# A change to a kernel

A Trainium2 kernel in Tile for eight cores. Each change is traced through the code before it is run; then its result is given, and at the end why.

## The reference

~~~python
import math
import jax, jax.numpy as jnp
from jax import lax
import numpy as np
D_MODEL = 1024
BATCH = 1
SEQ = 1024
DEPTH = 1
CHUNK = 64
D_MIX = D_MODEL
SB_HEADS = 8
SB_HEAD_DIM = 64
D_SB = SB_HEADS * SB_HEAD_DIM
CONV_GROUPS = 8
D_CONV = D_MIX - D_SB
CONV_WIDTH = 3
Q_BLOCK = 128
D_IN_PROJ = 3 * D_SB + 3 * D_CONV
PEER_HEADS = 8
N_KEYS = 128
N_EXPERTS = N_KEYS * N_KEYS
D_KEY = 256
D_HALF = D_KEY // 2
TOPK_HALF = 16
TOPK = 16
TOKEN_BLOCK = 128
EPS = 1e-6
kernel_name = "hymba_stickbreak_shortconv_peer_block"
def _rmsnorm(x, g):
    x32 = x.astype(jnp.float32)
    inv = lax.rsqrt(jnp.mean(x32 * x32, axis=-1, keepdims=True) + EPS)
    return (x32 * inv).astype(x.dtype) * g
def _stick_breaking(q, k, v):
    seq = q.shape[2]
    scale = 1.0 / math.sqrt(q.shape[-1])
    outs = []
    for i in range(seq // Q_BLOCK):
        q0 = i * Q_BLOCK
        kv_len = q0 + Q_BLOCK
        qb = q[:, :, q0:kv_len].astype(jnp.float32)
        kb = k[:, :, :kv_len].astype(jnp.float32)
        vb = v[:, :, :kv_len]
        z = jnp.einsum('bhqd,bhkd->bhqk', qb, kb) * scale
        t_pos = q0 + jnp.arange(Q_BLOCK)
        s_pos = jnp.arange(kv_len)
        mask = s_pos[None, :] < t_pos[:, None]
        log_beta = jax.nn.log_sigmoid(z)
        log_1m = jnp.where(mask, jax.nn.log_sigmoid(-z), 0.0)
        log_stick = lax.cumsum(log_1m, axis=3, reverse=True) - log_1m
        a = jnp.where(mask, jnp.exp(log_beta + log_stick), 0.0)
        outs.append(jnp.einsum('bhqk,bhkd->bhqd', a.astype(vb.dtype), vb))
    return jnp.concatenate(outs, axis=2)
def _short_conv(xc, b_gate, c_gate, conv_w):
    seq = xc.shape[1]
    u = c_gate * xc
    up = jnp.pad(u, ((0, 0), (CONV_WIDTH - 1, 0), (0, 0)))
    y = sum(conv_w[w] * up[:, w:w + seq] for w in range(CONV_WIDTH))
    return b_gate * y
def _peer(h, w_q, sub_keys, expert_u, expert_v):
    bsz, seq, d = h.shape
    tok = h.reshape(bsz * seq, d)
    q = (tok @ w_q).reshape(-1, PEER_HEADS, D_KEY)
    q1, q2 = q[..., :D_HALF], q[..., D_HALF:]
    s1 = jnp.einsum('thd,kd->thk', q1, sub_keys[0]).astype(jnp.float32)
    s2 = jnp.einsum('thd,kd->thk', q2, sub_keys[1]).astype(jnp.float32)
    v1, i1 = lax.top_k(s1, TOPK_HALF)
    v2, i2 = lax.top_k(s2, TOPK_HALF)
    cand_s = (v1[..., :, None] + v2[..., None, :]).reshape(-1, PEER_HEADS, TOPK_HALF * TOPK_HALF)
    cand_i = (i1[..., :, None] * N_KEYS + i2[..., None, :]).reshape(-1, PEER_HEADS, TOPK_HALF * TOPK_HALF)
    top_s, pos = lax.top_k(cand_s, TOPK)
    idx = jnp.take_along_axis(cand_i, pos, axis=-1)
    gate = jax.nn.softmax(top_s, axis=-1).astype(h.dtype)
    n_blk = tok.shape[0] // TOKEN_BLOCK
    xb = tok.reshape(n_blk, TOKEN_BLOCK, d)
    ib = idx.reshape(n_blk, TOKEN_BLOCK, PEER_HEADS, TOPK)
    gb = gate.reshape(n_blk, TOKEN_BLOCK, PEER_HEADS, TOPK)
    def block_fn(args):
        xt, it, gt = args
        u = expert_u[it]
        vv = expert_v[it]
        act = jax.nn.gelu(jnp.einsum('thkd,td->thk', u, xt), approximate=False)
        return jnp.einsum('thk,thkd->td', gt * act, vv)
    out = lax.map(block_fn, (xb, ib, gb))
    return out.reshape(bsz, seq, d)
def setup_float32(seed: int = 0) -> dict:
    key = jax.random.key(0)
    ks = jax.random.split(key, 16)
    f32 = jnp.float32
    def gain(k, n):
        return (1.0 + 0.02 * jax.random.normal(k, (DEPTH, n))).astype(f32)
    return {
        "x": jax.random.normal(ks[0], (BATCH, SEQ, D_MODEL), f32),
        "norm1_g": gain(ks[1], D_MODEL),
        "w_in": jax.random.normal(ks[2], (DEPTH, D_MODEL, D_IN_PROJ), f32) * D_MODEL ** -0.5,
        "q_norm_g": gain(ks[3], SB_HEAD_DIM),
        "k_norm_g": gain(ks[4], SB_HEAD_DIM),
        "conv_w": jax.random.normal(ks[5], (DEPTH, CONV_WIDTH, D_CONV), f32) * CONV_WIDTH ** -0.5,
        "sb_out_g": gain(ks[6], D_SB),
        "conv_out_g": gain(ks[7], D_CONV),
        "w_out": jax.random.normal(ks[8], (DEPTH, D_MIX, D_MODEL), f32) * D_MIX ** -0.5,
        "norm2_g": gain(ks[9], D_MODEL),
        "peer_w_q": jax.random.normal(ks[10], (DEPTH, D_MODEL, PEER_HEADS * D_KEY), f32) * D_MODEL ** -0.5,
        "peer_sub_keys": jax.random.normal(ks[11], (DEPTH, 2, N_KEYS, D_HALF), f32) * D_HALF ** -0.5,
        "peer_u": jax.random.normal(ks[12], (DEPTH, N_EXPERTS, D_MODEL), f32) * D_MODEL ** -0.5,
        "peer_v": jax.random.normal(ks[13], (DEPTH, N_EXPERTS, D_MODEL), f32) * 0.5,
    }
def reference_float32(x, norm1_g, w_in, q_norm_g, k_norm_g, conv_w, sb_out_g, conv_out_g,
              w_out, norm2_g, peer_w_q, peer_sub_keys, peer_u, peer_v):
    bsz, seq, _ = x.shape
    for l in range(DEPTH):
        h = _rmsnorm(x, norm1_g[l])
        proj = h @ w_in[l]
        q, k, v, xc, b_gate, c_gate = jnp.split(
            proj, [D_SB, 2 * D_SB, 3 * D_SB, 3 * D_SB + D_CONV, 3 * D_SB + 2 * D_CONV], axis=-1)
        q = _rmsnorm(q.reshape(bsz, seq, SB_HEADS, SB_HEAD_DIM), q_norm_g[l]).transpose(0, 2, 1, 3)
        k = _rmsnorm(k.reshape(bsz, seq, SB_HEADS, SB_HEAD_DIM), k_norm_g[l]).transpose(0, 2, 1, 3)
        v = v.reshape(bsz, seq, SB_HEADS, SB_HEAD_DIM).transpose(0, 2, 1, 3)
        sb = _stick_breaking(q, k, v).transpose(0, 2, 1, 3).reshape(bsz, seq, D_SB)
        cv = _short_conv(xc, b_gate, c_gate, conv_w[l])
        mixed = jnp.concatenate([_rmsnorm(sb, sb_out_g[l]), _rmsnorm(cv, conv_out_g[l])], axis=-1)
        x = x + mixed @ w_out[l]
        h2 = _rmsnorm(x, norm2_g[l])
        x = x + _peer(h2, peer_w_q[l], peer_sub_keys[l], peer_u[l], peer_v[l])
    return x
_drawn_inputs = setup_float32
def setup_float32(seed=0):
    import zlib
    import numpy as np
    out = dict(_drawn_inputs(seed))
    spreads = {}
    factors = {'q_norm_g': 11.161,
     'k_norm_g': 15.521,
     'conv_out_g': 2.81,
     'sb_out_g': 5.178,
     'norm2_g': 3.55}
    for name, (base, spread) in spreads.items():
        noise = np.random.default_rng([zlib.crc32(name.encode()), seed]).standard_normal(out[name].shape)
        drawn = base * np.exp(spread * noise) if base else spread * noise
        out[name] = __import__('jax').numpy.asarray(drawn.astype(out[name].dtype))
    for name, factor in factors.items():
        out[name] = (out[name] * factor).astype(out[name].dtype)
    return out
def setup_inputs():
    return {k: jnp.asarray(v).astype(jnp.bfloat16) for k, v in setup_float32(0).items()}
def reference(**inputs):
    out = reference_float32(**{k: v.astype(jnp.float32) for k, v in inputs.items()})
    return jax.tree.map(lambda v: v.astype(jnp.bfloat16), out)
~~~

## The kernel

This version passes the check below. Lines that stand in the diff are not repeated here, as marked.

~~~python
from concourse import mybir, bass
AF = mybir.ActivationFunctionType
OP = mybir.AluOpType
AX = mybir.AxisListType
BF = mybir.dt.bfloat16
F16 = mybir.dt.float16
F32 = mybir.dt.float32
I32 = mybir.dt.int32
GROUPS = [list(range(8))]
EPS = 1e-6
KB = 1024
# ... lines 12 to 17 stand in the diff
def kernel(tc, ins, outs):
    nc = tc.nc
    pid = nc.sync.partition_id()
# ... lines 21 to 26 stand in the diff
    with big_cm as big, nrm_cm as nrm, ps_cm as psp:
        def bt(shape, dt, off, name):
            return big.tile(shape, dt, name=name, offset=off)
        turn = {}
# ... lines 31 to 96 stand in the diff
        segs = []
        off = 0
        for a in range(8):
            nb = 16 // (a + 1)
            segs.append((a, off, nb))
            nc.gpsimd.iota(iotc[:, off:off + nb], pattern=[[1, nb]], base=a * 16, channel_multiplier=0)
            off += nb
# ... lines 104 to 265 stand in the diff
            enc = bt([128, 4, 2, 128], I32, 146 * KB, "enc")
            cand = bt([128, 4, 50], F32, 150 * KB, "cand")
            ra = bt([128, 4, 16, 16], BF, 151 * KB, "ra")
            rb = bt([128, 4, 16, 16], F32, 153 * KB, "rb")
            tmp = bt([128, 2, 128], F32, 157 * KB, "tmp")
            for m in range(2):
                qp = ps(name="qp")
                for d in range(8):
                    nc.tensor.matmul(qp[:], wq[:, d, m * 128:(m + 1) * 128], h2T[h][:, :, d, :], start=(d == 0), stop=(d == 7))
                nc.scalar.copy(qT[:, m, :], qp[:])
            vv = nrm.tile([128, 4, 2, 16], F32, name="vv")
            for t in range(4):
                spx = ps([128, 2, 128], F32, "spx")
                for j in range(2):
                    nc.tensor.matmul(spx[:, j, :], qT[:, j, t * 128:(t + 1) * 128], kT[:, j, :], start=True, stop=True)
                nc.vector.scalar_tensor_tensor(enc[:, t], spx[:].bitcast(I32), -128,
                                               iot[:].unsqueeze(1).to_broadcast([128, 2, 128]),
                                               op0=OP.bitwise_and, op1=OP.bitwise_or)
                for j in range(2):
                    ev = enc[:, t, j, :].bitcast(F32)
                    nc.vector.max(vv[:, t, j, 0:8], ev)
                    nc.vector.match_replace(tmp[:, j, :], vv[:, t, j, 0:8], ev, -3.0e38)
                    nc.vector.max(vv[:, t, j, 8:16], tmp[:, j, :])
            ii = nrm.tile([128, 4, 2, 16], I32, name="ii")
            nc.vector.tensor_scalar(ii[:], vv[:].bitcast(I32), 127, None, op0=OP.bitwise_and)
            ib = nrm.tile([128, 4, 2, 16], BF, name="ib")
            nc.vector.tensor_copy(ib[:], ii[:])
            for a, o, nb in segs:
                nc.vector.tensor_tensor(cand[:, :, o:o + nb], vv[:, :, 0, a:a + 1].to_broadcast([128, 4, nb]),
                                        vv[:, :, 1, 0:nb], op=OP.add)
            nc.vector.tensor_tensor(cand[:, :, tail_off:tail_off + 8], vv[:, :, 0, 8:16],
                                    vv[:, :, 1, 0:1].to_broadcast([128, 4, 8]), op=OP.add)
            ci = cand[:].bitcast(I32)
            nc.vector.scalar_tensor_tensor(ci, ci, -256, iotc[:].unsqueeze(1).to_broadcast([128, 4, 50]),
                                           op0=OP.bitwise_and, op1=OP.bitwise_or)
            top = nrm.tile([128, 4, 16], F32, name="top")
            for t in range(4):
                nc.vector.max(top[:, t, 0:8], cand[:, t, :])
                nc.vector.match_replace(tmp[:, 0, 0:50], top[:, t, 0:8], cand[:, t, :], -3.0e38)
                nc.vector.max(top[:, t, 8:16], tmp[:, 0, 0:50])
            pk = nrm.tile([128, 3, 4, 16], F32, name="pk")
            pos = nrm.tile([128, 4, 16], I32, name="pos")
            posb = nrm.tile([128, 4, 16], BF, name="posb")
            for j in range(2):
                if j == 0:
                    nc.vector.tensor_scalar(pos[:], top[:].bitcast(I32), 240, 4, op0=OP.bitwise_and, op1=OP.logical_shift_right)
                else:
                    nc.vector.tensor_scalar(pos[:], top[:].bitcast(I32), 15, None, op0=OP.bitwise_and)
                nc.vector.tensor_copy(posb[:], pos[:])
                for t in range(4):
                    nc.vector.tensor_tensor(ra[:, t], posb[:, t].unsqueeze(1).to_broadcast([128, 16, 16]),
                                            iotm[:, 0:16, :], op=OP.is_equal)
                    nc.vector.tensor_tensor(rb[:, t], ra[:, t], ib[:, t, j, :].unsqueeze(2).to_broadcast([128, 16, 16]), op=OP.mult)
                    nc.vector.tensor_reduce(out=pk[:, j, t, :], in_=rb[:, t].rearrange("p a k -> p k a"), axis=AX.X, op=OP.add)
            ex = nrm.tile([128, 4, 16], F32, name="ex")
            sm = nrm.tile([128, 4], F32, name="sm")
            nc.vector.tensor_tensor(ex[:], top[:], top[:, :, 0:1].to_broadcast([128, 4, 16]), op=OP.subtract)
            nc.scalar.activation(ex[:], ex[:], AF.Exp)
            nc.vector.tensor_reduce(out=sm[:], in_=ex[:], axis=AX.X, op=OP.add)
            nc.vector.reciprocal(sm[:], sm[:])
            nc.vector.tensor_tensor(pk[:, 2], ex[:], sm[:].unsqueeze(2).to_broadcast([128, 4, 16]), op=OP.mult)
            pr = bt([16, 8, 3, TO], F32, 146 * KB, "prsend")
            for j in range(3):
                pp = ps([16, 512], F32, "pp")
                for t in range(4):
                    nc.tensor.transpose(pp[:, t * 128:(t + 1) * 128], pk[:, j, t, :], idf[:])
                nc.scalar.copy(pr[:, :, j, :], pp[:].rearrange("k (s t) -> k s t", s=8))
            po = nrm.tile([128, 3, TO], F32, name="po")
            bcast(po[:], pr[:], rearrange="R k S j t -> S (R k) j t")
            pb = nrm.tile([128, 3, TO], BF, name="pb")
            nc.vector.tensor_copy(pb[:], po[:])
            return pb
        Gr = [bt([128, 8, 16, TO], BF, (128 + 16 * h) * KB, f"Gr{h}") for h in range(NH)]
        def gates(h, pb):
            Gs = bt([128, 8, 16, TO], BF, 112 * KB, "Gs")
            gv = Gs[:].rearrange("p c i t -> p t (c i)")
            for c in range(TO // 16):
                ts = slice(c * 16, c * 16 + 16)
                A = bt([128, 128, 16], BF, (160 + 8 * (c % 2)) * KB, "ohA")
                B = bt([128, 128, 16], BF, (164 + 8 * (c % 2)) * KB, "ohB")
                nc.vector.tensor_tensor(A[:], iotm[:], pb[:, 0, ts].unsqueeze(1).to_broadcast([128, 128, 16]), op=OP.is_equal)
                nc.vector.tensor_tensor(B[:], iotm[:], pb[:, 1, ts].unsqueeze(1).to_broadcast([128, 128, 16]), op=OP.is_equal)
                nc.vector.tensor_tensor(B[:], B[:], pb[:, 2, ts].unsqueeze(1).to_broadcast([128, 128, 16]), op=OP.mult)
                for t4 in range(4):
                    g = ps([128, 4, 128], F32, "g")
                    for i in range(4):
                        t = t4 * 4 + i
# ... lines 353 to 407 stand in the diff
~~~

## The check

Each version is built for the chip and then run in the instruction-level simulator with its race detector on. The run must end, and the outputs must be finite and agree with the reference within bounds. A version can fail by a data race, a semaphore race, a deadlock, NaN or inf, wrong values, a read of memory that it has not written, or a refusal by the build. The simulator fills memory that was never written with NaN and refuses most reads of bytes that still belong to an earlier tile. Tile gives a tile its slot at its first write; tiles of one tag take their slots in the order in which the code first writes them, while other ready work may be reordered; a deadlock over slots is found when the kernel is built. The race detector takes semaphore waits and drains, with what follows from them, as order. Queue order serves between TensorE's matmuls and transposes, except in the row-tile case below; on another engine it does not order a compute instruction's write after an earlier compute instruction's read, whatever the distance. It also counts as data races, when nothing orders them, two engines on one PSUM bank and 32-partition quadrant, reads included; two matmuls from different row tiles of one tiling mode into one bank and quadrant; and two Pool instructions in which different Q7 cores both read or both write the same 16 partitions, the cores being counted from each operand's start partition. A wait on an engine's compute instruction covers its earlier compute instructions. Most reads of SBUF or PSUM bytes last written under another tensor's name are refused, padding included.

## Change 1, to the kernel above

~~~diff
--- before.py
+++ after.py
@@ -12,6 +12,7 @@
 NH = 2
 TH = 512
 TO = 64
+BIG = 1.0e30
 def input_shard_spec():
     cores = ("core_a", "core_b", "hbm")
     return {"peer_u": (None, cores, None), "peer_v": (None, cores, None)}
@@ -21,6 +22,7 @@
     pida = nc.scalar.partition_id()
     x = ins["x"][0]
     out = outs[0][0]
+    E = mybir.EngineType
     big_cm = tc.sbuf_pool(name="big", bufs=1)
     nrm_cm = tc.sbuf_pool(name="nrm", bufs=1)
     ps_cm = tc.psum_pool(name="ps", bufs=8)
@@ -31,66 +33,75 @@
         def rt(shape, dt, offs, name):
             turn[name] = turn.get(name, -1) + 1
             return bt(shape, dt, offs[turn[name] % len(offs)], name)
-        def ps(shape=(128, 512), dt=F32, name="b"):
-            return psp.tile(list(shape), dt, name=name, tag="b")
+        def ps(shape=(128, 512), dt=F32, name="b", tag="b"):
+            return psp.tile(list(shape), dt, name=name, tag=tag, bufs=3 if tag == "u" else 5)
         def bcast(dst, src, **kw):
             with tc.collective(replica_groups=GROUPS, shared_outs=[dst], sems=1) as cc:
                 (r,) = cc.sems
                 inc = cc.remote_dma_broadcast_einops(dst, src, remote_sem=r, **kw)
                 cc.wait_inc(r, inc, acquire=[dst])
-        xT = bt([128, 8, 1024], BF, 112 * KB, "xT")
+        def rsqrt(dst, src, scale, tmp):
+            t, a = tmp
+            nc.vector.tensor_scalar(t, src, scale, EPS, op0=OP.mult, op1=OP.add)
+            nc.vector.tensor_scalar(a.bitcast(I32), t.bitcast(I32), 1, None, op0=OP.logical_shift_right)
+            nc.vector.tensor_scalar(dst.bitcast(I32), a.bitcast(I32), -1.0, float(0x5F375A86), op0=OP.mult, op1=OP.add)
+            for _ in range(3):
+                nc.vector.tensor_tensor(a, dst, dst, op=OP.mult)
+                nc.vector.scalar_tensor_tensor(a, a, -0.5, t, op0=OP.mult, op1=OP.mult)
+                nc.vector.scalar_tensor_tensor(dst, a, 1.5, dst, op0=OP.add, op1=OP.mult)
+        g1t = nrm.tile([8, 128], BF, name="g1t")
+        nc.scalar.dma_start(out=g1t[:], in_=ins["norm1_g"][0].rearrange("(a p) -> a p", p=128))
+        xT = [bt([128, 1024], BF, (112 + 2 * d) * KB, f"xT{d}") for d in range(8)]
+        wraw = [bt([128, 2, 6, 64], BF, int(144 + 1.5 * d) * KB, f"wraw{d}") for d in range(0, 8, 2)]
+        wi = ins["w_in"][0].rearrange("(a p) (g c) -> p a g c", p=128, g=6)
         for d in range(8):
-            nc.sync.dma_start_transpose(out=xT[:, d, :], in_=x[:, d * 128:(d + 1) * 128])
-        gt = nrm.tile([20, 128], BF, name="gt")
+            nc.sync.dma_start_transpose(out=xT[d][:], in_=x[:, d * 128:(d + 1) * 128])
+            nc.scalar.dma_start(out=wraw[d // 2][:, d % 2], in_=wi[:, d, :, bass.ds(pida * 64, 64)])
+        gt = nrm.tile([28, 128], BF, name="gt")
         nc.gpsimd.memset(gt[:], 0.0)
-        nc.scalar.dma_start(out=gt[0:8, :], in_=ins["norm1_g"][0].rearrange("(a p) -> a p", p=128))
+        nc.scalar.dma_start(out=gt[0:8, :], in_=ins["norm2_g"][0].rearrange("(a p) -> a p", p=128))
         nc.scalar.dma_start(out=gt[8:16, 0:64], in_=ins["sb_out_g"][0].rearrange("(a p) -> a p", p=64))
         nc.scalar.dma_start(out=gt[8:16, 64:128], in_=ins["conv_out_g"][0].rearrange("(a p) -> a p", p=64))
         nc.scalar.dma_start(out=gt[16:17, 0:64], in_=ins["q_norm_g"][:, :])
         nc.scalar.dma_start(out=gt[16:17, 64:128], in_=ins["k_norm_g"][:, :])
         nc.scalar.dma_start(out=gt[17:20, 64:128], in_=ins["conv_w"][0][:, bass.ds(pida * 64, 64)])
-        wraw = bt([128, 8, 6, 64], BF, 128 * KB, "wraw")
-        wi = ins["w_in"][0].rearrange("(a p) (g c) -> p a g c", p=128, g=6)
-        for d in range(8):
-            nc.scalar.dma_start(out=wraw[:, d], in_=wi[:, d, :, bass.ds(pida * 64, 64)])
         kT = nrm.tile([128, 2, 128], BF, name="keysT")
         for j in range(2):
             nc.sync.dma_start_transpose(out=kT[:, j, :], in_=ins["peer_sub_keys"][0, j])
-        UT = bt([128, 8, 2048], BF, 0, "UT")
-        for d in range(8):
-            nc.sync.dma_start_transpose(out=UT[:, d, :], in_=ins["peer_u"][0][:, d * 128:(d + 1) * 128])
+        xoT = []
+        for h in range(NH):
+            t = bt([128, 8, TO], BF, (144 + h) * KB, f"xoT{h}")
+            for d in range(8):
+                nc.scalar.dma_start(out=t[:, d, :], in_=xT[d][:, bass.ds(pida * TO + h * TH, TO)])
+            xoT.append(t)
         wout = bt([128, 8, 1024], BF, 32 * KB, "wout")
         for half in range(2):
             nc.sync.dma_start(out=wout[half * 64:half * 64 + 64],
                               in_=ins["w_out"][0][half * 512:(half + 1) * 512, :].rearrange("(r p) d -> p r d", p=64))
-        g2b = bt([TO, 1024], BF, 152 * KB, "g2b")
-        nc.sync.dma_start(out=g2b[:], in_=ins["norm2_g"][0].partition_broadcast(TO))
-        xo = []
-        for h in range(NH):
-            t = bt([TO, 1024], BF, (140 + 2 * h) * KB, f"xo{h}")
-            nc.sync.dma_start(out=t[:], in_=x[bass.ds(pid * TO + h * TH, TO), :])
-            xo.append(t)
+        UT = [bt([128, 8, 1024], BF, 16 * KB * e, f"UT{e}") for e in range(2)]
+        def load_u(e):
+            for d in range(8):
+                nc.sync.dma_start_transpose(out=UT[e][:, d, :],
+                                            in_=ins["peer_u"][0][e * 1024:(e + 1) * 1024, d * 128:(d + 1) * 128])
+        load_u(0)
         wq = nrm.tile([128, 8, 256], BF, name="wq")
         nc.sync.dma_start(out=wq[:], in_=ins["peer_w_q"][0].rearrange("(a p) c -> p a c", p=128)[:, :, bass.ds(pid * 256, 256)])
         ones = nrm.tile([128, 128], BF, name="ones")
         nc.vector.memset(ones[:], 1.0)
-        zeros = nrm.tile([128, 128], BF, name="zeros")
-        nc.vector.memset(zeros[:], 0.0)
         blk = nrm.tile([128, 128], BF, name="blk")
         nc.vector.memset(blk[:], 0.0)
         nc.vector.memset(blk[0:64, 0:64], 1.0)
         nc.vector.memset(blk[64:128, 64:128], 1.0)
-        tri = nrm.tile([128, 128], BF, name="tri")
-        nc.gpsimd.affine_select(out=tri[:], in_=ones[:], pattern=[[-1, 128]], base=0,
-                                channel_multiplier=1, compare_op=OP.is_gt, fill=0.0)
-        msk = nrm.tile([128, 128], BF, name="msk")
-        nc.gpsimd.affine_select(out=msk[:], in_=ones[:], pattern=[[1, 128]], base=0,
-                                channel_multiplier=-1, compare_op=OP.is_gt, fill=0.0)
         idb = nrm.tile([128, 128], BF, name="idb")
         nc.gpsimd.affine_select(out=idb[:], in_=ones[:], pattern=[[1, 128]], base=0,
                                 channel_multiplier=-1, compare_op=OP.is_equal, fill=0.0)
+        tri = nrm.tile([128, 128], BF, name="tri")
+        nc.gpsimd.affine_select(out=tri[:], in_=ones[:], pattern=[[-1, 128]], base=0,
+                                channel_multiplier=1, compare_op=OP.is_ge, fill=0.0)
+        hid = nrm.tile([128, 128], BF, name="hid")
+        nc.gpsimd.tensor_scalar(hid[:], tri[:], BIG, None, op0=OP.mult)
         idf = nrm.tile([128, 128], F32, name="idf")
-        nc.vector.tensor_copy(idf[:], idb[:])
+        nc.gpsimd.tensor_copy(idf[:], idb[:])
         iot = nrm.tile([128, 128], I32, name="iot")
         nc.gpsimd.iota(iot[:], pattern=[[1, 128]], base=0, channel_multiplier=0)
         iotc = nrm.tile([128, 50], I32, name="iotc")
@@ -104,162 +115,184 @@
         nc.gpsimd.iota(iotc[:, off:off + 8], pattern=[[16, 8]], base=8 * 16, channel_multiplier=0)
         tail_off = off
         iotm = nrm.tile([128, 128, 16], BF, name="iotm")
-        nc.vector.tensor_copy(iotm[:], iot[:].unsqueeze(2).to_broadcast([128, 128, 16]))
-        sel = nrm.tile([128, 4, 64], BF, name="sel")
-        nc.vector.memset(sel[:], 0.0)
-        for m in range(4):
-            nc.vector.tensor_reduce(out=sel[:, m, 16 * m:16 * m + 16],
-                                    in_=idb[:].rearrange("p (r i) -> p i r", i=16), axis=AX.X, op=OP.max)
-        gp = ps([128, 20], BF, "gp")
-        nc.tensor.transpose(gp[:], gt[:], idb[0:20, 0:20])
-        gc = nrm.tile([128, 20], F32, name="gc")
+        nc.gpsimd.tensor_copy(iotm[:], iot[:].unsqueeze(2).to_broadcast([128, 128, 16]))
+        sel = nrm.tile([128, 4, 128], BF, name="sel")
+        nc.gpsimd.memset(sel[:], 0.0)
+        def fill_sel():
+            nc.vector.tensor_reduce(out=sel[:, 0, 0:16], in_=idb[:].rearrange("p (r i) -> p i r", i=16), axis=AX.X, op=OP.max)
+            for m in range(1, 4):
+                nc.vector.tensor_copy(sel[:, m, 32 * m:32 * m + 16], sel[:, 0, 0:16])
+        epsc = nrm.tile([128, 1], F32, name="epsc")
+        nc.vector.memset(epsc[:], EPS)
+        eps2 = nrm.tile([128, 1], F32, name="eps2")
+        nc.vector.memset(eps2[:], EPS * EPS)
+        g1p = ps([128, 8], BF, "g1p", "u")
+        nc.tensor.transpose(g1p[:], g1t[:], idb[0:8, 0:8])
+        g1c = nrm.tile([128, 8], F32, name="g1c")
+        nc.vector.tensor_copy(g1c[:], g1p[:])
+        N2 = [slice(0, 512), slice(512, 1024)]
+        pj = [[ps(name=f"pj{g}{n}", tag="b" if n == 0 else "u") for n in range(2)] for g in range(3)]
+        sx = [ps(name=f"sx{n}") for n in range(2)]
+        for d in range(8):
+            wg = rt([128, 384], F16, [156 * KB, 157 * KB, 158 * KB], "wg")
+            nc.vector.tensor_scalar(wg[:], wraw[d // 2][:, d % 2].rearrange("p g c -> p (g c)"), g1c[:, d:d + 1], None, op0=OP.mult)
+            sq = rt([128, 1024], BF, [160 * KB, 162 * KB, 164 * KB], "sqx")
+            nc.vector.tensor_tensor(sq[:], xT[d][:], xT[d][:], op=OP.mult)
+            for g in range(3):
+                for n in range(2):
+                    nc.tensor.matmul(pj[g][n][:], wg[:, g * 128:(g + 1) * 128], xT[d][:, N2[n]],
+                                     start=(d == 0), stop=(d == 7))
+            for n in range(2):
+                nc.tensor.matmul(sx[n][:], ones[:], sq[:, N2[n]], start=(d == 0), stop=(d == 7))
+        gp = ps([128, 28], BF, "gp")
+        nc.tensor.transpose(gp[:], gt[:], idb[0:28, 0:28])
+        gc = nrm.tile([128, 28], F32, name="gc")
         nc.vector.tensor_copy(gc[:], gp[:])
         gqk = nrm.tile([128, 1], F32, name="gqk")
         nc.vector.tensor_scalar(gqk[0:64], gc[0:64, 16:17], 0.125, None, op0=OP.mult)
-        nc.vector.tensor_copy(gqk[64:128], gc[64:128, 16:17])
-        wg = bt([128, 8, 384], F16, 134 * KB, "wg")
-        for d in range(8):
-            nc.vector.tensor_scalar(wg[:, d, :], wraw[:, d].rearrange("p g c -> p (g c)"), gc[:, d:d + 1], None, op0=OP.mult)
-        pj = [[ps(name=f"pj{g}{n}") for n in range(2)] for g in range(3)]
-        sx = [ps(name=f"sx{n}") for n in range(2)]
-        for d in range(8):
-            sq = rt([128, 1024], BF, [144 * KB, 146 * KB], "sqx")
-            nc.vector.tensor_tensor(sq[:], xT[:, d, :], xT[:, d, :], op=OP.mult)
-            for g in range(3):
-                for n in range(2):
-                    nc.tensor.matmul(pj[g][n][:], wg[:, d, g * 128:(g + 1) * 128], xT[:, d, n * 512:(n + 1) * 512],
-                                     start=(d == 0), stop=(d == 7))
-            for n in range(2):
-                nc.tensor.matmul(sx[n][:], ones[:], sq[:, n * 512:(n + 1) * 512], start=(d == 0), stop=(d == 7))
-        N2 = [slice(0, 512), slice(512, 1024)]
-        inv = bt([128, 1024], F32, 80 * KB, "inv")
-        inv2 = bt([128, 1024], F32, 84 * KB, "inv2")
-        e2 = bt([128, 1024], F32, 88 * KB, "e2")
-        tq = bt([128, 1024], F32, 92 * KB, "tq")
-        xcs = bt([128, 1024], F32, 96 * KB, "xcs")
-        uu = bt([128, 1024], F32, 100 * KB, "uu")
-        yy = bt([128, 1024], F32, 104 * KB, "yy")
-        bs = bt([128, 1024], F32, 108 * KB, "bs")
-        epsc = nrm.tile([128, 1], F32, name="epsc")
-        nc.vector.memset(epsc[:], EPS)
-        qkT = bt([64, 2, 1024], F16, 154 * KB, "qkT")
+        nc.vector.tensor_scalar(gqk[64:128], gc[64:128, 16:17], -1.0, None, op0=OP.mult)
+        qT, kN, vs, inv, mixed = [], [], [], [], []
+        H = slice(64, 128)
         for n in range(2):
-            s = N2[n]
-            sqk = rt([128, 512], BF, [148 * KB, 149 * KB], "sqk")
+            o4 = 48 * KB + 8 * KB * n
+            sqk = bt([128, 512], BF, (182 + n) * KB, f"sqk{n}")
             nc.scalar.activation(sqk[:], pj[0][n][:], AF.Square)
-            sk = ps(name="sk")
+            e2 = bt([128, 512], F32, o4, f"e2{n}")
+            nc.scalar.activation(e2[:], sx[n][:], AF.Identity, scale=EPS / 1024, bias=eps2[:])
+            iv = bt([128, 512], F32, o4 + 2 * KB, f"inv{n}")
+            nc.scalar.activation(iv[:], sx[n][:], AF.Sqrt, scale=1.0 / 1024, bias=epsc[:])
+            sk = ps(name="sk", tag="b")
             nc.tensor.matmul(sk[:], blk[:], sqk[:], start=True, stop=True)
-            nc.vector.tensor_scalar(e2[:, s], sx[n][:], EPS / 1024, EPS * EPS, op0=OP.mult, op1=OP.add)
-            nc.vector.scalar_tensor_tensor(tq[:, s], sk[:], 1.0 / 64, e2[:, s], op0=OP.mult, op1=OP.add)
-            nc.scalar.activation(tq[:, s], tq[:, s], AF.Ln)
-            nc.scalar.activation(tq[:, s], tq[:, s], AF.Exp, scale=-0.5)
-            nc.vector.scalar_tensor_tensor(qkT[:, 0, s], pj[0][n][0:64], gqk[0:64], tq[0:64, s], op0=OP.mult, op1=OP.mult)
-            nc.vector.scalar_tensor_tensor(qkT[:, 1, s], pj[0][n][64:128], gqk[64:128], tq[64:128, s], op0=OP.mult, op1=OP.mult)
-            nc.scalar.activation(inv[:, s], sx[n][:], AF.Ln, scale=1.0 / 1024, bias=epsc[:])
-            nc.scalar.activation(inv2[:, s], inv[:, s], AF.Exp, scale=-1.0)
-            nc.scalar.activation(inv[:, s], inv[:, s], AF.Exp, scale=-0.5)
-        vT = bt([64, 1024], BF, 150 * KB, "vT")
-        vs = nrm.tile([128, 8, 64], BF, name="vs")
-        for n in range(2):
-            nc.vector.tensor_tensor(vT[:, N2[n]], pj[1][n][0:64], inv[0:64, N2[n]], op=OP.mult)
-        vp = ps([128, 8, 64], BF, "vp")
-        for j in range(8):
-            nc.tensor.transpose(vp[:, j, :], vT[:, j * 128:(j + 1) * 128], idb[0:64, 0:64])
-        nc.vector.tensor_copy(vs[:], vp[:])
-        mixed = [nrm.tile([128, TH], BF, name=f"mixed{h}") for h in range(NH)]
-        def conv():
-            H = slice(64, 128)
-            for n in range(2):
-                s = N2[n]
-                nc.vector.tensor_tensor(xcs[H, s], pj[1][n][H], inv2[H, s], op=OP.mult)
-                nc.vector.tensor_tensor(uu[H, s], pj[2][n][H], xcs[H, s], op=OP.mult)
-                nc.vector.tensor_tensor(bs[H, s], pj[2][n][0:64], inv[0:64, s], op=OP.mult)
-            nc.vector.tensor_scalar(yy[H, :], uu[H, :], gc[H, 19:20], None, op0=OP.mult)
-            nc.vector.scalar_tensor_tensor(yy[H, 1:1024], uu[H, 0:1023], gc[H, 18:19], yy[H, 1:1024], op0=OP.mult, op1=OP.add)
-            nc.vector.scalar_tensor_tensor(yy[H, 2:1024], uu[H, 0:1022], gc[H, 17:18], yy[H, 2:1024], op0=OP.mult, op1=OP.add)
-            for h in range(NH):
-                nc.vector.tensor_tensor(mixed[h][H, :], yy[H, N2[h]], bs[H, N2[h]], op=OP.mult)
-        l2 = bt([128, 8, 512], F32, 160 * KB, "l2")
+            tq = bt([128, 512], F32, o4 + 4 * KB, f"tq{n}")
+            nc.vector.scalar_tensor_tensor(tq[:], sk[:], 1.0 / 64, e2[:], op0=OP.mult, op1=OP.add)
+            nc.scalar.activation(tq[:], tq[:], AF.Sqrt)
+            nc.vector.reciprocal(iv[:], iv[:])
+            nc.vector.reciprocal(tq[:], tq[:])
+            q = bt([64, 512], F16, (176 + n) * KB, f"qT{n}")
+            k = bt([64, 512], F16, (178 + n) * KB, f"kN{n}")
+            nc.vector.scalar_tensor_tensor(k[:], pj[0][n][64:128], gqk[64:128], tq[64:128], op0=OP.mult, op1=OP.mult)
+            nc.vector.scalar_tensor_tensor(q[:], pj[0][n][0:64], gqk[0:64], tq[0:64], op0=OP.mult, op1=OP.mult)
+            vT = bt([64, 512], BF, (180 + n) * KB, f"vT{n}")
+            nc.vector.tensor_tensor(vT[:], pj[1][n][0:64], iv[0:64], op=OP.mult)
+            vp = ps([128, 4, 64], BF, "vp")
+            for j in range(4):
+                nc.tensor.transpose(vp[:, j, :], vT[:, j * 128:(j + 1) * 128], idb[0:64, 0:64])
+            v = bt([128, 4, 64], BF, 116 * KB + 512 * n, f"vs{n}")
+            nc.scalar.copy(v[:], vp[:])
+            qT.append(q); kN.append(k); vs.append(v); inv.append(iv)
+            mixed.append(bt([128, TH], BF, (114 + n) * KB, f"mixed{n}"))
+        uu = [bt([128, 514], F32, 160 * KB + 2112 * n, f"uu{n}") for n in range(2)]
+        def conv(n):
+            o4 = 164 * KB + 512 + 4 * KB * n
+            xcs = bt([128, 512], F32, o4, f"xcs{n}")
+            bs = bt([128, 512], F32, o4 + 2 * KB, f"bs{n}")
+            u = uu[n]
+            nc.vector.tensor_tensor(xcs[H], pj[1][n][H], inv[n][H], op=OP.mult)
+            nc.vector.tensor_tensor(xcs[H], xcs[H], inv[n][H], op=OP.mult)
+            nc.vector.tensor_tensor(u[H, 2:514], pj[2][n][H], xcs[H], op=OP.mult)
+            nc.vector.tensor_tensor(bs[H], pj[2][n][0:64], inv[n][0:64], op=OP.mult)
+            if n == 0:
+                nc.gpsimd.memset(u[H, 0:2], 0.0)
+            else:
+                nc.gpsimd.tensor_copy(u[H, 0:2], uu[0][H, 512:514])
+            y = xcs
+            nc.gpsimd.tensor_scalar(y[H], u[H, 2:514], gc[H, 19:20], None, op0=OP.mult)
+            for w in (1, 0):
+                tp = bt([128, 512], F32, (150 + 2 * w) * KB, f"tap{n}{w}")
+                nc.gpsimd.tensor_scalar(tp[H], u[H, w:512 + w], gc[H, 17 + w:18 + w], None, op0=OP.mult)
+                nc.gpsimd.tensor_tensor(y[H], y[H], tp[H], op=OP.add)
+            nc.gpsimd.tensor_tensor(mixed[n][H, :], y[H], bs[H], op=OP.mult)
+        l2 = [bt([128, 512], F32, (96 + 2 * j) * KB, f"l2{j}") for j in range(8)]
         def attention(q):
             nj = 4 * q + 4
-            t1 = 512 * (q + 1)
             S = None
+            Cs = {}
             cols = {}
             for j in range(nj - 1, -1, -1):
-                lo = max(512 * q, 128 * j)
-                N = t1 - lo
-                c0 = lo - 512 * q
+                c0 = max(0, 128 * j - 512 * q)
+                N = 512 - c0
                 cols[j] = (c0, N)
-                z = ps(name="z")
-                nc.tensor.matmul(z[:, :N], qkT[:, 1, j * 128:(j + 1) * 128], qkT[:, 0, lo:t1], start=True, stop=True)
-                sp = rt([128, 512], BF, [80 * KB, 81 * KB, 82 * KB], "sp")
-                nc.scalar.activation(sp[:, c0:512], z[:, :N], AF.Softplus)
-                nc.scalar.activation(l2[:, j, c0:512], z[:, :N], AF.Softplus, scale=-1.0)
-                if j >= 4 * q:
-                    nc.vector.tensor_tensor(sp[:, c0:c0 + 128], sp[:, c0:c0 + 128], msk[:], op=OP.mult)
+                diag = j >= 4 * q
+                kj = kN[j // 4][:, (j % 4) * 128:(j % 4) * 128 + 128]
+                z = ps(name="z", tag="u" if q == 0 else "b")
+                nc.tensor.matmul(z[:, :N], kj, qT[q][:, c0:512], start=True, stop=not diag)
+                if diag:
+                    nc.tensor.matmul(z[:, 0:128], idb[:], hid[:], start=False, stop=True)
+                sp = rt([128, 512], F16, [128 * KB, 129 * KB, 130 * KB], "sp")
+                nc.scalar.activation(sp[:, c0:512], z[:, :N], AF.Softplus, scale=-1.0)
                 C = ps(name="C")
-                nc.tensor.matmul(C[:, :N], tri[:], sp[:, c0:512], start=True, stop=(S is None))
+                nc.tensor.matmul(C[:, :N], kj, qT[q][:, c0:512], start=True, stop=False)
+                if diag:
+                    nc.tensor.matmul(C[:, 0:128], idb[:], hid[:], start=False, stop=False)
+                nc.tensor.matmul(C[:, :N], tri[:], sp[:, c0:512], start=False, stop=(S is None))
                 if S is not None:
                     nc.tensor.matmul(C[:, c0p - c0:N], ones[:], S[:, c0p:512], start=False, stop=True)
-                nc.vector.tensor_tensor(l2[:, j, c0:512], l2[:, j, c0:512], C[:, :N], op=OP.add)
+                if q == 0:
+                    Cs[j] = C[:, :N]
+                else:
+                    nc.vector.tensor_copy(l2[j][:, :N], C[:, :N])
+                    Cs[j] = l2[j][:, :N]
                 if j > 0:
+                    S2 = rt([128, 512], BF, [131 * KB, 132 * KB, 133 * KB], "S")
                     if S is None:
-                        S = sp
+                        nc.vector.tensor_copy(S2[:, c0:512], sp[:, c0:512])
                     else:
-                        S2 = rt([128, 512], BF, [83 * KB, 84 * KB, 85 * KB], "S")
                         if c0p > c0:
                             nc.vector.tensor_copy(S2[:, c0:c0p], sp[:, c0:c0p])
                         nc.vector.tensor_tensor(S2[:, c0p:512], sp[:, c0p:512], S[:, c0p:512], op=OP.add)
-                        S = S2
+                    S = S2
                     c0p = c0
-            o = ps(name="o")
-            nc.tensor.matmul(o[0:64, :], zeros[:, 0:64], vs[:].rearrange("p a b -> p (a b)"), start=True, stop=False)
-            for j in range(nj - 1, -1, -1):
+            o = ps(name="o", tag="u" if q == 0 else "b")
+            for j in range(nj):
                 c0, N = cols[j]
-                a = rt([128, 512], BF, [86 * KB, 87 * KB, 88 * KB], "a")
-                nc.scalar.activation(a[:, c0:512], l2[:, j, c0:512], AF.Exp, scale=-1.0)
-                if j >= 4 * q:
-                    nc.vector.tensor_tensor(a[:, c0:c0 + 128], a[:, c0:c0 + 128], msk[:], op=OP.mult)
-                nc.tensor.matmul(o[0:64, c0:512], vs[:, j, :], a[:, c0:512], start=False, stop=(j == 0))
+                a = rt([128, 512], BF, [134 * KB, 135 * KB, 136 * KB], "a")
+                nc.scalar.activation(a[:, c0:512], Cs[j], AF.Exp, scale=-1.0)
+                nc.tensor.matmul(o[0:64, c0:512], vs[j // 4][:, j % 4, :], a[:, c0:512], start=(j == 0), stop=(j == nj - 1))
             nc.vector.tensor_copy(mixed[q][0:64, :], o[0:64, :])
-        gout_done = []
         def scale_wout():
             for r in range(8):
-                nc.vector.tensor_scalar(wout[:, r, :].bitcast(F16), wout[:, r, :], gc[:, 8 + r:9 + r], None, op0=OP.mult) \
-                    if False else nc.vector.tensor_scalar(wout[:, r, :], wout[:, r, :], gc[:, 8 + r:9 + r], None, op0=OP.mult)
+                nc.gpsimd.tensor_scalar(wout[:, r, :], wout[:, r, :], gc[:, 8 + r:9 + r], None, op0=OP.mult)
         h2T = [bt([128, 8, 8, TO], BF, (64 + 8 * h) * KB, f"h2T{h}") for h in range(NH)]
-        x1 = [nrm.tile([TO, 1024], F32, name=f"x1_{h}") for h in range(NH)]
+        x1n = [bt([128, 1024], F32, (176 + 4 * h) * KB, f"x1n{h}") for h in range(NH)]
+        x1p = [bt([128, 8, 4, 32], F32, 184 * KB, f"x1p{h}") for h in range(NH)]
         def post(h):
-            mr = bt([128, 8, TO], BF, 96 * KB, "mr")
+            t = "u" if h == 0 else "b"
+            mr = bt([128, 8, TO], BF, 137 * KB, "mr")
             bcast(mr[:], mixed[h][:].rearrange("p (s t) -> p s t", s=8), rearrange="R p S t -> S p R t")
-            msq = bt([128, 8, TO], BF, 97 * KB, "msq")
+            msq = bt([128, 8, TO], BF, 138 * KB, "msq")
             nc.vector.tensor_tensor(msq[:], mr[:], mr[:], op=OP.mult)
-            mp = ps(name="mp")
+            mp = ps(name="mp", tag=t)
             for r in range(8):
                 nc.tensor.matmul(mp[:, :TO], blk[:], msq[:, r, :], start=(r == 0), stop=(r == 7))
-            im = nrm.tile([128, TO], F32, name="im")
-            nc.scalar.activation(im[:], mp[:, :TO], AF.Ln, scale=1.0 / 512, bias=epsc[:])
-            nc.scalar.activation(im[:], im[:], AF.Exp, scale=-0.5)
-            mn = bt([128, 8, TO], F16, 98 * KB, "mn")
-            nc.vector.tensor_tensor(mn[:], mr[:], im[:].unsqueeze(1).to_broadcast([128, 8, TO]), op=OP.mult)
-            xp = [ps(name=f"xp{n}") for n in range(2)]
-            for r in range(8):
-                for n in range(2):
-                    nc.tensor.matmul(xp[n][0:TO, :], mn[:, r, :], wout[:, r, N2[n]], start=(r == 0), stop=(r == 7))
+            im = nrm.tile([128, 3, TO], F32, name="im")
+            rsqrt(im[:, 0], mp[:, :TO], 1.0 / 512, (im[:, 1], im[:, 2]))
+            mn = bt([128, 8, TO], F16, 139 * KB, "mn")
+            nc.vector.tensor_tensor(mn[:], mr[:], im[:, 0].unsqueeze(1).to_broadcast([128, 8, TO]), op=OP.mult)
+            xp = ps([128, 8, TO], F32, name="xp", tag=t)
+            for d in range(8):
+                for r in range(8):
+                    nc.tensor.matmul(xp[:, d, :], wout[:, r, d * 128:(d + 1) * 128], mn[:, r, :], start=(r == 0), stop=(r == 7))
+            x1 = bt([128, 8, TO], F32, 140 * KB, "x1")
+            nc.vector.tensor_tensor(x1[:], xp[:], xoT[h][:], op=OP.add)
+            xs = bt([128, 8, TO], BF, 142 * KB, "xs")
+            nc.vector.tensor_tensor(xs[:], x1[:], x1[:], op=OP.mult)
+            np_ = ps(name="np", tag=t)
+            for d in range(8):
+                nc.tensor.matmul(np_[:, :TO], ones[:], xs[:, d, :], start=(d == 0), stop=(d == 7))
+            nc.gpsimd.tensor_copy(x1p[h][:, :, :, 0:16], x1[:].rearrange("p d (m i) -> p d m i", m=4))
+            iv2 = nrm.tile([128, 3, TO], F32, name="iv2")
+            rsqrt(iv2[:, 0], np_[:, :TO], 1.0 / 1024, (iv2[:, 1], iv2[:, 2]))
+            xg = bt([128, 8, TO], F32, 112 * KB, "xg")
+            nc.gpsimd.tensor_tensor(xg[:], x1[:], gc[:, 0:8].unsqueeze(2).to_broadcast([128, 8, TO]), op=OP.mult)
+            ho = bt([128, 8, TO], BF, 143 * KB, "ho")
+            nc.vector.tensor_tensor(ho[:], xg[:], iv2[:, 0].unsqueeze(1).to_broadcast([128, 8, TO]), op=OP.mult)
+            bcast(h2T[h][:], ho[:], repeat="R p a t -> S p R a t")
+        def x1_natural(h):
             for n in range(2):
-                nc.vector.tensor_tensor(x1[h][:, N2[n]], xp[n][0:TO, :], xo[h][:, N2[n]], op=OP.add)
-            h2 = bt([TO, 1024], BF, 100 * KB, "h2")
-            s2 = nrm.tile([TO, 1], F32, name="s2")
-            nc.scalar.activation(h2[:], x1[h][:], AF.Square, accum_out=s2[:])
-            nc.scalar.activation(s2[:], s2[:], AF.Ln, scale=1.0 / 1024, bias=epsc[0:TO])
-            nc.scalar.activation(s2[:], s2[:], AF.Exp, scale=-0.5)
-            nc.vector.scalar_tensor_tensor(h2[:], x1[h][:], s2[:], g2b[:], op0=OP.mult, op1=OP.mult)
-            hp = ps([128, 8, TO], BF, "hp")
-            for d in range(8):
-                nc.tensor.transpose(hp[:, d, :], h2[:, d * 128:(d + 1) * 128], idb[0:TO, 0:TO])
-            ho = bt([128, 8, TO], BF, 99 * KB, "ho")
-            nc.vector.tensor_copy(ho[:], hp[:])
-            bcast(h2T[h][:], ho[:], repeat="R p a t -> S p R a t")
+                xt = ps([128, 4, 128], F32, name="xt")
+                for d in range(4):
+                    nc.tensor.transpose(xt[:, d, :], x1p[h][:, n * 4 + d].rearrange("p m i -> p (m i)"), idf[:])
+                nc.scalar.copy(x1n[h][:, N2[n]], xt[:].rearrange("p a b -> p (a b)"))
         prs = [None] * NH
         def router(h):
             qT = bt([128, 2, 512], F16, 144 * KB, "qT")
@@ -353,55 +386,66 @@
                         nc.tensor.matmul(g[:, i, :], B[:, :, t], A[:, :, t], start=True, stop=True)
                     nc.scalar.copy(gv[:, c * 16 + t4 * 4:c * 16 + t4 * 4 + 4, :], g[:])
             bcast(Gr[h][:], Gs[:], rearrange="R p S i t -> S p R i t")
-        W = [bt([128, 16, TH], BF, (80 + 16 * h) * KB, f"W{h}") for h in range(NH)]
+        W = [[bt([128, TH], BF, (80 + 16 * h + i) * KB, f"W{h}_{i}") for i in range(16)] for h in range(NH)]
         def up(h):
             for i in range(16):
-                u = ps(name="u")
+                u = ps(name="u", tag="u")
                 for d in range(8):
-                    nc.tensor.matmul(u[:], UT[:, d, i * 128:(i + 1) * 128], h2T[h][:, :, d, :].rearrange("p r (m t) -> p m r t", t=16), start=(d == 0), stop=(d == 7))
-                nc.scalar.activation(W[h][:, i, :], u[:], AF.Gelu)
+                    nc.tensor.matmul(u[:], UT[i // 8][:, d, (i % 8) * 128:(i % 8 + 1) * 128],
+                                     h2T[h][:, :, d, :].rearrange("p r (m t) -> p m r t", t=16), start=(d == 0), stop=(d == 7))
+                nc.scalar.activation(W[h][i][:], u[:], AF.Gelu)
         def weigh(h):
             for i in range(16):
-                wv = W[h][:, i, :].rearrange("p (m r t) -> p m r t", m=4, r=8)
+                wv = W[h][i][:].rearrange("p (m r t) -> p m r t", m=4, r=8)
                 nc.vector.tensor_tensor(wv, wv, Gr[h][:, :, i, :].rearrange("p r (m t) -> p m r t", t=16), op=OP.mult)
         def down(h, V):
-            part = bt([128, 4, 1024], BF, 64 * KB, "part")
-            rcv = bt([128, 4, 1024], BF, 72 * KB, "rcv")
-            fin = bt([TO, 1024], BF, 160 * KB, "fin")
             for m in range(4):
-                yp = [ps(name=f"yp{n}") for n in range(2)]
-                for i in range(16):
-                    lw = W[h][:, i, m * 128:(m + 1) * 128]
-                    for n in range(2):
-                        nc.tensor.matmul(yp[n][:], lw, V[:, i, N2[n]], start=(i == 0), stop=(i == 15))
+                part = bt([128, 1024], BF, (64 + 2 * m) * KB, f"part{m}")
+                rcv = bt([128, 1024], BF, (72 + 2 * m) * KB, f"rcv{m}")
                 for n in range(2):
-                    nc.scalar.copy(part[:, m, N2[n]], yp[n][:])
-            bcast(rcv[:], part[:], rearrange="R (S i) m d -> S (R i) m d")
-            for n in range(2):
-                fp = ps(name="fp")
-                for m in range(4):
-                    nc.tensor.matmul(fp[0:TO, :], sel[:, m, :], rcv[:, m, N2[n]], start=(m == 0), stop=(m == 3))
-                nc.vector.tensor_tensor(fin[:, N2[n]], fp[0:TO, :], x1[h][:, N2[n]], op=OP.add)
-            fall = bt([TO, 8, 1024], BF, (112 if h == 0 else 128) * KB, f"fall{h}")
-            bcast(fall[:], fin[:], repeat="R p d -> S p R d")
-            nc.sync.dma_start(out=out[h * TH:(h + 1) * TH, :].rearrange("(r p) d -> p r d", p=TO), in_=fall[:])
-        conv()
+                    yp = ps(name=f"yp{n}", tag="u")
+                    for i in range(16):
+                        nc.tensor.matmul(yp[:], W[h][i][:, m * 128:(m + 1) * 128], V[i // 4][:, i % 4, N2[n]],
+                                         start=(i == 0), stop=(i == 15))
+                    if n == 0:
+                        nc.scalar.copy(part[:, N2[n]], yp[:])
+                    else:
+                        nc.vector.tensor_copy(part[:, N2[n]], yp[:])
+                bcast(rcv[:], part[:], rearrange="R (S i) d -> S (R i) d")
+                q = slice(32 * m, 32 * m + 16)
+                fin = bt([128, 1024], BF, (16 + 2 * (4 * h + m)) * KB, f"fin{h}{m}")
+                for n in range(2):
+                    fp = ps(name="fp")
+                    nc.tensor.matmul(fp[:], sel[:, m, :], rcv[:, N2[n]], start=True, stop=True)
+                    nc.vector.tensor_tensor(fin[q, N2[n]], fp[q, :], x1n[h][q, N2[n]], op=OP.add)
+                fall = bt([128, 8, 1024], BF, (112 if (m + h) % 2 == 0 else 0) * KB, f"fall{h}{m}")
+                bcast(fall[q], fin[q], repeat="R p d -> S p R d")
+                nc.sync.dma_start(out=out[h * TH:(h + 1) * TH, :].rearrange("(r k p) d -> p k r d", p=16, k=4)[:, m],
+                                  in_=fall[q])
+        with tc.manual_schedule(engines={E.Activation}):
+            attention(0)
+        conv(0)
         scale_wout()
-        attention(0)
         post(0)
-        attention(1)
+        x1_natural(0)
+        load_u(1)
+        conv(1)
+        with tc.manual_schedule(engines={E.Activation}):
+            attention(1)
         post(1)
+        x1_natural(1)
+        V = [bt([128, 4, 1024], BF, (32 + 8 * q) * KB, f"V{q}") for q in range(4)]
+        vsrc = ins["peer_v"][0].rearrange("(g p) d -> p g d", p=128)
+        for q in range(4):
+            nc.sync.dma_start(out=V[q][:], in_=vsrc[:, q * 4:q * 4 + 4])
+        fill_sel()
         pb0 = router(0)
         gates(0, pb0)
         up(0)
         pb1 = router(1)
         gates(1, pb1)
         up(1)
-        V = bt([128, 16, 1024], BF, 32 * KB, "V")
-        vsrc = ins["peer_v"][0].rearrange("(g p) d -> p g d", p=128)
-        for q in range(4):
-            nc.sync.dma_start(out=V[:, q * 4:q * 4 + 4], in_=vsrc[:, q * 4:q * 4 + 4])
         weigh(0)
+        weigh(1)
         down(0, V)
-        weigh(1)
         down(1, V)
~~~

### Trace

1. The hunks, in order.
   - Constant `BIG` and `E`.
   - `ps` splits PSUM into tag `b` (5 slots) and tag `u` (3).
   - New `rsqrt` on VectorE. `xT`, `wraw` and `UT` are split. `xoT` (144/145 KB) replaces `xo`, and `gt` grows to 28 rows.
   - `zeros` and `msk` go; `hid` arrives and `tri` becomes `is_ge`. `sel` is 128 wide and is filled by `fill_sel`.
   - The projection uses `wg` at 156 to 158 KB and `sqx` at 160 to 164 KB.
   - Norms go by `Sqrt` and `reciprocal`. `conv(n)` moves partly to Pool.
   - `attention` adds the mask by matmul.
   - `post` works transposed and writes `x1p` (184 KB). `x1_natural` transposes it into `x1n` (176/180 KB).
   - `down` broadcasts per `m`. The calls are reordered, with `manual_schedule` on Activation.

2. PSUM tags in the projection. First writes for `d=0` are pj00(b), pj01(u), pj10(b), pj11(u), pj20(b), pj21(u), sx0(b), sx1(b). That makes 5 `b` and 3 `u`, all full; `g1p` left `u` after its copy. Next is `gp`, a sixth `b`. Does it wait on something that waits for it? pj00 is freed only after `k` and `q`, which need `gqk`, hence `gc`, hence `gp`. But sx0 is read only by the `Identity` and `Sqrt` activations, with `eps2` and `epsc`, so its slot frees without `gp`, and slots come from a free pool. `sk` then takes the slot of `gp` after `gc`. No cycle.

3. Slots in `attention(0)`. pj10 and pj20 hold two of the `b` slots, leaving three, while the four `C` tiles (`Cs[j] = C[:, :N]`) live until the exponentials, which begin at j=0. The fourth `C` needs `conv(0)` to free pj10 or pj20. `conv(0)` reads `pj`, `inv` and `gc` only, and its VectorE work is outside the pinned Activation engine, so it can run. `z` and `o` use `u`, where pj11 and pj21 leave one slot, and each `z` is freed by its softplus. It closes.

4. Attention arithmetic. `gqk[64:128]` is negated, so `z` holds minus the logit. `hid` is 1e30 where s >= t, added by `idb` to columns 0:128 of the diagonal block. `Softplus` with scale -1 gives 0 there, and `Exp` of -1e30 gives 0. `tri` as `lhsT` sums p >= s, the inclusive sum, so C is -z + softplus(z) + later sticks, the reference exponent negated. `o` starts at j=0, whose `c0` is 0 for both q, so `start=True` covers all 512 columns. Correct.

5. `rsqrt`: the integer view is shifted by one, then -a + 0x5F375A86 is computed in fp32, which loses low bits only; three Newton steps repair that. `a = -0.5*a*t` then `dst = (a+1.5)*dst` is the right iteration.

6. `conv`: Pool operands all start at 64 (`H`), so the same cores meet the same partitions of `u`, `y`, `tp`. No Pool operand is in PSUM. `u[H,0:2]` gets zero or the tail of `uu[0]`, written before any tap read. `uu1` ends at 160 KB + 4168 bytes, below 164.5 KB. It closes.

7. Space. `big` tops at 184 KB + 4096 = 192512 bytes. `nrm`: `iotm` 4096, `wq` 4096, `keysT` 512, five bf16 squares 1280, `idf` and `iot` 1024, `iotc` about 224, `sel` 1024, `gt` and `g1t` 512, gains and constants about 300. Router tiles are about 4130, `im` and `iv2` 1536. Total about 18734. Sum 211246 against about 208 KiB. It fits narrowly.

8. `x1n0` sits at 176 to 180 KB over `qT0`, `qT1`, `kN0` and `kN1`. `x1_natural(0)` stands before `attention(1)`, which still reads `qT1`, `kN0` and `kN1`. Is that a cycle? Its `nc.scalar.copy` must wait until those tiles are released, and meanwhile its two `xt` tiles hold two `b` slots. Three remain for `z`, `C` and `o` of `attention(1)`, which suffices if the copy may be passed on Activation. Only activations inside the `with` are printed as manually ordered. Whether the copy before the block may move past it is builder behaviour that the lines do not settle, so a deadlock remains possible but not shown.

9. `x1p`, who writes what is read? Allocation: `bt([128, 8, 4, 32], F32, 184 * KB, ...)`, 4096 bytes per partition. The only write is `nc.gpsimd.tensor_copy(x1p[h][:, :, :, 0:16], ...)`: in each 32-column group, columns 0 to 15. The read is `nc.tensor.transpose(xt[:, d, :], x1p[h][:, n * 4 + d].rearrange("p m i -> p (m i)"), idf[:])`, 128 columns. For n=0, d=0 that is columns 0..127 of the first block, of which 16..31, 48..63, 80..95 and 112..127 have no writer. The last trip, n=1, d=3, is the same.

10. Could an earlier write cover them? `sqk1` ends at 184 KB, `x1n1` ends at 184 KB, and nothing else in `big` lies above that. No memset of `x1p` is in the printed lines, unlike `sel`, which gets `nc.gpsimd.memset(sel[:], 0.0)`. `x1p1` shares the address and leaves the same gaps. So half of the bytes are never written and hold the NaN fill.

11. Does harmlessness save it? Transposing sends column j of the input to partition j, so the bad values land on partitions 32m+16 to 32m+31 of `xt`, then in `x1n` by `nc.scalar.copy`. The final add uses only `x1n[h][q]` with q = 32m..32m+16, so the outputs would stay clean. But the transpose itself reads unwritten memory and the copy moves NaN. The check names an unwritten read as a failure whether or not its result is used.

12. `down`: `sel[:, m]` puts the sum at rows 32m..32m+15, and `fin[q]` and `fall[q]` are written and read on those rows only. `fill_sel` copies the `sel[:, 0, 0:16]` pattern for m = 1 to 3. `rcv` is filled on all 128 partitions before its matmul. The `(r k p)` store has r=8, k=4, p=16, which matches `(S, m, 16)` tokens, and `up` orders columns m, r, t. Consistent.

13. Ranking. The transpose in `x1_natural(0)` reading the unwritten half of `x1p0` happens on every schedule. The slot question of step 8 would precede it at build but is only possible. The NaN it carries is a consequence of the same read. The forecast is a refused read of unwritten memory at the first `x1_natural` transpose.

Verdict before the run: it reads memory that it has not written, or goes out of bounds (chance of passing: 14 in 100).

### Result

The version produced NaN or inf.

~~~text
concourse.bass_interp.WorkerFailure: Worker process crashed during simulation: 1 (exit code 1), 2 (exit code 1), 3 (exit code 1), 4 (exit code 1), 5 (exit code 1), 6 (exit code 1), 7 (exit code 1), 8 (exit code 1)
Worker 1 raised bass_rust.NonfiniteError: xt_653 has 32768 nan elements, 50%
(The other workers' errors are in this exception's `raised`, and on stderr.)
~~~

## Trying a fix

Steps 9 to 11 found this fault. The message's `xt` is the [128, 4, 128] transpose output: 65536 elements, of which 32768, the reported 50%, come from unwritten columns 16 to 31 of each `x1p` group. Each of `x1p0` and `x1p1` gets its own fill before the copy in `post`.

~~~diff
--- before.py
+++ after.py
@@ -280,4 +280,5 @@
             for d in range(8):
                 nc.tensor.matmul(np_[:, :TO], ones[:], xs[:, d, :], start=(d == 0), stop=(d == 7))
+            nc.gpsimd.memset(x1p[h][:], 0.0)
             nc.gpsimd.tensor_copy(x1p[h][:, :, :, 0:16], x1[:].rearrange("p d (m i) -> p d m i", m=4))
             iv2 = nrm.tile([128, 3, TO], F32, name="iv2")
~~~

The memset covers all 1024 columns of each `x1p` tile, so both transposes read zeros or `x1`. It adds no space. Both Pool writes start at partition 0, and the copy overlaps the memset, so Tile keeps their order; `x1p1` waits for the last read of `x1p0`. The build already passed its slot check. What remains is a fault hidden later, in `attention(1)`, the router or `down`, none of which the failed run proves clean. Chance of passing: 77 in 100.

The patched version gave wrong values.

~~~text
AssertionError: relative error 4.305200e-02 > 2e-2
assert 0.043051998894117496 < 0.02
~~~

### A second try, on top of the first

The first fault is gone: the run now ends finite, and the 4.305200e-02 it hid shows. Its likely source is `attention`. With inclusive `tri` (`is_ge`), `C` adds minus the logit to the own softplus after that was rounded into F16 `sp`. Gains of about 11.161 and 15.521 give logits near 11.161 * 15.521 = 173 in spread. Between 128 and 256 the F16 step is 0.125, so the difference, which should be near 0, is wrong by up to 0.0625 and `Exp` by about 6 percent; larger logits do worse. The old code took softplus of the negated logit directly and kept the own term out of its rounded sum. The own term needs its rounding residue back. An `idb` matmul into `C` supplies it and keeps the change's single softplus and mask by matmul.

~~~diff
--- before.py
+++ after.py
@@ -220,9 +220,14 @@
                     nc.tensor.matmul(z[:, 0:128], idb[:], hid[:], start=False, stop=True)
                 sp = rt([128, 512], F16, [128 * KB, 129 * KB, 130 * KB], "sp")
-                nc.scalar.activation(sp[:, c0:512], z[:, :N], AF.Softplus, scale=-1.0)
+                s32 = rt([128, 512], F32, [80 * KB, 82 * KB, 84 * KB], "s32")
+                nc.scalar.activation(s32[:, c0:512], z[:, :N], AF.Softplus, scale=-1.0)
+                nc.vector.tensor_copy(sp[:, c0:512], s32[:, c0:512])
+                lo = rt([128, 512], F16, [86 * KB, 87 * KB, 88 * KB], "lo")
+                nc.vector.tensor_tensor(lo[:, c0:512], s32[:, c0:512], sp[:, c0:512], op=OP.subtract)
                 C = ps(name="C")
                 nc.tensor.matmul(C[:, :N], kj, qT[q][:, c0:512], start=True, stop=False)
                 if diag:
                     nc.tensor.matmul(C[:, 0:128], idb[:], hid[:], start=False, stop=False)
+                nc.tensor.matmul(C[:, :N], idb[:], lo[:, c0:512], start=False, stop=False)
                 nc.tensor.matmul(C[:, :N], tri[:], sp[:, c0:512], start=False, stop=(S is None))
                 if S is not None:
~~~

`sp` plus `lo` restores the own softplus to about 1e-4, so the cancellation leaves a small error and only harmless rounding stays in the later sticks. The tiles take 80 to 89 KB, which nothing printed uses before `W0` in `up(0)`. No PSUM slot is added, though VectorE now stands between softplus and `C`, a small slot risk. The main doubt is whether another rounding also feeds the 4.3 percent through the router's choices. Chance of passing: 77 in 100.

The patched version passed the check.

The pass confirms both repairs for the simulated check; the patched version was not run on a chip. The second patch changed only the `s32` and `lo` path, so it, and not the memset, brought the error within bounds. It cures the rounding fault. The first try looked for a hidden fault only in `attention(1)`, the router or `down`; the rounding is in `attention(0)` as well, whose result feeds the very transpose whose output stopped the first run. The cure has a price: each block gains a VectorE copy, a subtraction and an `idb` matmul. How far below 2e-2 the error fell is not shown.

## Why change 1 failed

The first rule comes from the check's text: memory never written is NaN. Before the change no padding existed: `x1[h]` was written over its whole width and added directly in `down`.

On a chip that read does no harm to the outputs: the Trainium skill's TensorE page gives the transpose as `in.T @ identity`, so an output row depends on its own input column alone, and the final add reads only `x1n[h][q]`, rows 32m to 32m+15.

The second fault is numerical and would meet a chip too. A rounded value may be cancelled against an exact one of its own size only where its rounding error is small beside what the difference needs: that error scales with the large terms and stays when they are gone. Two lines protected the old code, `tri` with `is_gt` and the softplus with `scale=-1.0` written straight into F32 `l2`. There, a large softplus met rounding only in the sticks of other keys, where `Exp` of its negative is already near 0.

The trace in hindsight. For the failure that showed first, the cause and place were right; the manner was not. Steps 9 to 11 decided it, and they hold about the missing writer and where the padding lands.

Step 13 is false in "a refused read of unwritten memory": the read ran, and the simulator raised a `NonfiniteError` on the transpose's output.

Step 4 is false in its closing "Correct.": the algebra holds, but it was done in exact numbers and did not ask what F16 `sp` does to -z + softplus(z). The run after the memset showed wrong values, and the `lo` term brought them within bounds.

Step 8 left open whether the copy may pass the Activation block. The build finished, and the patched version passes with that call order, so no slot deadlock arises.

To carry over. When an instruction reads a padded tile over its full width, as the transpose does here, check that the padding is written first, even if what it becomes is never used. When a change rewrites a formula into an equal one, check its largest terms too: if they cancel, each must be kept more exactly than the small difference needs.
